# A change to a kernel

A Trainium2 kernel in raw Bass. Each change is traced through the code before it is run; then its result is given, and at the end why.

## The inputs

From the reference program:

~~~python
D_MODEL = 1024
BATCH = 1
SEQ = 512
DEPTH = 2
GRID_W = 64
CTX_LEN = 256
HEAD_DIM = 64
NA_HEADS = 8
NA_WIN_H = 8
NA_WIN_W = 16
GQA_Q_HEADS = 8
GQA_KV_HEADS = 2
GQA_REP = GQA_Q_HEADS // GQA_KV_HEADS
NA_WIDTH = NA_HEADS * HEAD_DIM
GQA_Q_WIDTH = GQA_Q_HEADS * HEAD_DIM
GQA_KV_WIDTH = GQA_KV_HEADS * HEAD_DIM
IN_SIZES = (NA_WIDTH, NA_WIDTH, NA_WIDTH, GQA_Q_WIDTH, GQA_KV_WIDTH, GQA_KV_WIDTH, D_MODEL, D_MODEL)
IN_COLS = sum(IN_SIZES)
IN_SPLITS = tuple(int(v) for v in np.cumsum(IN_SIZES)[:-1])
D_FF = -(-(8 * D_MODEL) // (3 * 256)) * 256
Q_BLOCK = 128
ROPE_THETA = 10000.0
EPS = 1e-6
SCALE = HEAD_DIM ** -0.5
DEPTH_2 = 1
CHUNK = 64
PLE_DIM = 256
D_MIX = D_MODEL
D_CONV = D_MIX // 2
D_LRU = D_MIX - D_CONV
CONV_HEADS = 8
LRU_HEADS = 8
LRU_HEAD_DIM = D_LRU // LRU_HEADS
CONV_WIDTH = 31
LRU_CONV_WIDTH = 4
LRU_C = 8.0
N_GROUPS = 4
EXPERTS_PER_GROUP = 8
N_EXPERTS = N_GROUPS * EXPERTS_PER_GROUP
TOP_K = 2
D_EXPERT = D_MODEL // 2
ROUTE_BLOCK = 128
def setup_inputs(seed=0):
    out = dict(first_inputs(seed))
    for name, value in second_inputs(seed + 1).items():
        if name != "x":
            out[name + "_2"] = value
    return out
def setup_inputs(seed=0):
    import zlib
    import numpy as np
    out = dict(_drawn_inputs(seed))
    spreads = {}
    factors = {'norm1': 4.526,
     'na_rpb': 4.149,
     'q_gain': 8.0,
     'k_gain': 8.0,
     'conv_dw_b_2': 2.967,
     'conv_ln_b_2': 3.854,
     'lru_b_r_2': 8.0,
     'lru_b_i_2': 13.361,
     'b_group_2': 4.986,
     'b_expert_2': 5.378,
     'g_ple_2': 7.754,
     'g_ple_proj_2': 2.884}
    for name, (base, spread) in spreads.items():
        noise = np.random.default_rng([zlib.crc32(name.encode()), seed]).standard_normal(out[name].shape)
        drawn = base * np.exp(spread * noise) if base else spread * noise
        out[name] = __import__('jax').numpy.asarray(drawn.astype(out[name].dtype))
    for name, factor in factors.items():
        out[name] = (out[name] * factor).astype(out[name].dtype)
    return out
~~~

## The kernel

This version passes the check below. Parts that the changes do not touch are left out, as marked.

~~~python
import concourse.bass as bass
from concourse import mybir
from contextlib import ExitStack
import numpy as np
P = 128
D = 1024
KD = D // P
NL, NC = 512, 256
T = NL + NC
LAYERS = 2
FF = 2816
KF = FF // P
# ... lines 13 to 19 left out
FFQ = (6, KH - 6)
# ... lines 21 to 43 left out
SCALED = {}
for _kind, _t in MIX_HALVES:
    for _name in {"g": "g", "v": "su", "x": "x", "l": "l"}[_kind]:
        SCALED[_name, _t] = len(SCALED) + 1
# ... lines 48 to 80 left out
EVICTS = {"na": "AV", "ctx": "V", "gqa": "VAV"}
# ... lines 82 to 95 left out
TAPS, LTAPS = 31, 4
SHORT_AT, RECURRENCE_AT = 12, 27
PE_CONV = (3,)
# ... lines 99 to 102 left out
def build(nc, stream, vecs, consts, xT, ctxT, bias, experts, router, router_b, lru_w, w_ple, pT, w_gate, out):
# ... lines 104 to 110 left out
    with es:
        def sb(name, shape):
            return es.enter_context(nc.sbuf_tensor(name, shape, fp32))
        def sem(name):
            return es.enter_context(nc.semaphore(name))
# ... lines 116 to 133 left out
        UW = at("second_block", 14336, 28160)
        h2_parts = at("h2_parts", 4096, 2 * KD * NL, f32r)
        both_norms = at("both_norms", 16512, 8 * NL)
        mix_scratch = at("mix_scratch", 12288, 4 * NL)
# ... lines 138 to 162 left out
        def view(t, at, *shape):
            n = int(np.prod(shape))
            ap = t[:, at:at + n]
            return ap.rearrange("p (a b) -> p a b", b=shape[-1]) if len(shape) == 2 else ap
        HS = [view(h_parts, i * KD * T, KD, T) for i in range(2)]
        SR = [view(BR, i * 2 * D, 2, D) for i in range(2)]
        KU = view(BR, 256, 5, T)
        KL = [view(kn_low, 0, 4, T)[:, t, :] for t in range(4)] + [kg_low[:, :]]
        KNA, Y = view(B, 0, 4, T), view(B, 3072, 8, T)
        QNA, QG = view(B, 3072, 4, T), view(B, 6144, 4, T)
        KG = view(B, 9216, 1, T)
        V = view(B, 9984, 6, 640)
        RAWH, SQH, NGH, CGH = (view(B, 13824 + i * 1536, 2, T) for i in range(4))
        PBN, PTN = view(B, 13824, 3, 512), view(B, 15360, 2, 1024)
        VS, BIAS = view(B, 17408, 3, 512), view(B, 19200, 4, 768)
        PTG, PBG = view(B, 13824, 2, 2 * T), view(B, 19200, 3, T)
        YS2 = [view(y_parts, i * KD * T, KD, T) for i in range(2)]
        M = Y
        MS2 = YS2
        RAW, SQ, CG = view(B, 0, 2, T), view(B, 1536, 2, T), view(B, 3072, 2, T)
        NG = SQ
        TM = view(B, 4608, 4, T)
        GS = [view(g_parts, i * KH * T, KH, T) for i in range(2)]
# ... lines 186 to 192 stand in the diff
        MIX = [view(mix_up, 0, KD, NL), view(mix_low, 0, KD, NL)]
        ps = [es.enter_context(nc.psum_tensor(f"ps{i}", [P, 1024], fp32)) for i in range(4)]
        ident = cst[:, 0:128]
        onesm = cst[:, CST["ones"]:CST["ones"] + P]
# ... lines 197 to 203 left out
        def vcol(name, i=0, n=1):
            return vec[:, VEC[name] + i:VEC[name] + i + n]
# ... lines 206 to 221 left out
        lo_done = sem("both_parts_ready")
        h_sum = sem("h_odd_tiles")
        h_hi, h_lov, h_lop = sem("h_upper"), sem("h_lower_even"), sem("h_lower_odd")
        y_hi, y_lo = sem("y_or_m_upper"), sem("y_or_m_lower")
# ... lines 226 to 231 stand in the diff
        scaled, sig_ok, gl_ok, xr_t = sem("halves_scaled"), sem("conv_gates_ready"), sem("lru_gelu_ready"), sem("short_taps")
        mix_hi = sem("mixed_upper_ready")
        mix_lo, mix_loc = sem("lru_mixed_lower"), sem("conv_mixed_lower")
        v_t, v_k = sem("v_turned"), sem("v_kept")
# ... lines 236 to 255 left out
        UC = view(UW, 0, 4, TAPS - 1 + NL)
        XL = view(UW, 2176, 4, LTAPS - 1 + NL)
        GL = view(UW, 4240, 4, NL)
        CV = view(UW, 6288, 4, NL)
        XR = view(UW, 8336, 4, NL)
        LA = view(UW, 10384, 4, NL)
        LU = view(UW, 12432, 4, NL)
# ... lines 263 to 270 stand in the diff
        SEL, SELG, SELT, GH = (scr[:, 1024 + 512 * i:1536 + 512 * i] for i in range(4))
        GT = view(scr, 3072, 4, 2 * CAP)
        mp = m_parts.rearrange("p (a b) -> p a b", b=T)
        PICK = mp[:, 0, 0:NL]
        YP = [mp[:, 2 + 2 * i:4 + 2 * i, 0:NL] for i in range(2)]
        WP = view(scr, 5120, 2, D)
        PTT = view(scr, 7168, 2, NL)
        SGM = UW[:, 27648:28160]
        EB = view(UW, 8192, KD, NL)
        EQ = view(UW, 14336, KD, NL)
        PG = view(UW, 12288, 2, NL)
        RE = UW[:, 13312:13824]
# ... lines 283 to 295 left out
        wb_in, wb_zero = sem("lru_weights_in"), sem("lru_weights_zeroed")
# ... lines 297 to 299 left out
        conv_t = sem("conv_taps")
        conv_p, conv_k, conv_kp = sem("conv_products"), sem("conv_kept"), sem("conv_product_kept")
        diag, lconv = sem("diagonals"), sem("short_conv_ready")
# ... lines 303 to 422 left out
        def _(pe):
# ... lines 424 to 436 left out
            def product(s, parts, nt, per=0, i=0, tile=0, start=True, stop=True, ready=None):
                pe.wait_ge(lo_done, per * i + splits(s))
                last_k = CHUNKS[s // 2] - 1
                for k in range(last_k + 1):
                    if ready:
                        ready(k)
                    for a, b in pieces(nt):
                        for n, (x, y) in enumerate(((0, 0), (0, 1), (1, 0))):
                            last = nc.tensor.matmul(ps[s % 2][:, a:b], part(x, s)[:, k, :], parts[y][:, tile + k, a:b],
                                                    start=start and k == 0 and n == 0,
                                                    stop=stop and k == last_k and n == 2)
                last.then_inc(steps, 1)
            def h_tile(n):
                return lambda k: pe.wait_ge((h_lov, h_lop)[k % 2], 4 * n + k // 2 + 1)
            kept = []
# ... lines 452 to 485 left out
            for l in range(LAYERS):
# ... lines 487 to 536 left out
                NP = len(pairs)
# ... lines 538 to 616 left out
                for i in range(NP + 2):
                    ready = range(len(EVICTS[kind(pairs[i - 1])])) if 1 <= i <= NP else []
# ... lines 619 to 635 left out
                def merge_round(i):
                    for j in range(4):
                        for half in range(2):
# ... lines 639 to 642 left out
                            else:
                                tile = 0 if j == 1 else 4
                                first = isinstance(i, int) and half == 0
                                product(s, YS2, nt, 8, i, tile,
                                        ready=(lambda k: pe.wait_ge(y_lo, 16 * l + tile + k + 1)) if first else None)
# ... lines 648 to 651 left out
                for j in range(8):
                    wait_half(s0 + j)
                    product(s0 + j, MS2, nt, ready=(lambda k: pe.wait_ge(y_lo, 16 * l + 9 + k)) if j == 0 else None)
                spread_sum(2 * l + 1, nt)
                for hf in range(2):
                    s0 = 2 * SLOT0[l, f"ffn_in{hf}"]
                    def ffn_in_slots(j0, j1, i=0):
                        for j in range(2 * j0, 2 * j1):
                            half_free(s0 + j, 4, i)
                            product(s0 + j, HS, nt, 4, i, ready=h_tile(2 * l + 1) if hf == 0 and j == 0 else None)
# ... lines 662 to 666 left out
                    def ffn_out_round(i):
                        for j in range(4):
# ... lines 669 to 671 left out
                            product(s0 + j, GS, nt, 4, i, FFQ[0] * (j // 2), start=j < 2, stop=j >= 2,
                                    ready=(lambda k: pe.wait_ge(gs_lo, done + FFQ[0] * (j // 2) + k + 1)) if first else None)
# ... lines 674 to 676 left out
            def feature_sums():
                pe.wait_ge(both_sums, 16)
                for x in range(2):
                    for c in range(4):
                        last = nc.tensor.matmul(ps[2][:, 4 * x + c:4 * x + c + 1], SUMS[:, x, c * P:(c + 1) * P],
                                                onesm[:, 0:1], start=True, stop=True)
                last.then_inc(both_ms, 1)
            def spread_both():
                pe.wait_ge(both_diag, 2)
# ... lines 686 to 691 stand in the diff
                for j in range(8):
                    t, g = j // 2, j % 2
                    if g == 0:
                        pe.wait_ge(lconv, t + 1)
# ... lines 696 to 698 left out
                    nc.tensor.matmul(bank, WB[:, g, t, :], XR[:, t, :], start=True, stop=True).then_inc(gpe, 1)
            def convolve(n):
                t = PE_CONV[n]
                pe.wait_ge(scaled, SCALED["u", t])
# ... lines 703 to 709 stand in the diff
                pe.wait_ge(conv_k, 3)
                pe.wait_ge(conv_kp, 1)
                for t in range(4):
                    last = nc.tensor.matmul(ps[2][:, 0:NL], onesm, CV[:, t, :], start=t == 0, stop=t == 3)
# ... lines 714 to 716 left out
                    pe.wait_ge(lns, t + 1)
                    last = nc.tensor.matmul(ps[3][:, 0:NL], onesm, TH[:, t, :], start=t == 0, stop=t == 3)
                last.then_inc(lnm, 1)
            s0 = 2 * SLOT0[2, "w_in2"]
# ... lines 721 to 731 stand in the diff
                if j == 13:
                    conv_mean()
                if j == 14:
                    conv_variance()
            s0 = 2 * SLOT0[2, "w_out2"]
            for j in range(8):
                s = s0 + j
                wait_half(s)
                product(s, MIX, NL, ready=(lambda k: pe.wait_ge((mix_lo, mix_loc)[k // 4], k % 4 + 1)) if j == 0 else None)
# ... lines 741 to 748 left out
            for c in range(3):
                if c < 2:
                    wait_half(2 * N_STREAM + c)
                for k in range(KD):
                    last = nc.tensor.transpose(ps[c][:, k * P:(k + 1) * P], H[:, k, c * P:(c + 1) * P], ident)
# ... lines 754 to 763 left out
            for k in range(KD):
                last = nc.tensor.transpose(ps[0][:, k * P:(k + 1) * P], H[:, k, 3 * P:4 * P], ident)
# ... lines 766 to 872 left out
        def _(act):
# ... lines 874 to 882 left out
            def keep_mod(n):
                act.wait_ge(steps, 2 * n + 2)
                act.activation(mrow[:, :], ps[3][:, 512:768], ACT.Copy).then_inc(mod_kept, 1)
# ... lines 886 to 898 left out
            def root(n, nt):
                act.wait_ge(ms_ready, n + 1)
                act.activation(rms[:, 0:nt // P], ps[2][:, 0:nt // P], ACT.Sqrt, bias=epsc[:, 0:1]).then_inc(rooted, 1)
            def upper_h(l, which, nt):
                n = 2 * l + which
                for k in range(KD):
                    act.wait_ge(normed, 8 * n + k + 1)
                    for kind, (a, b) in enumerate(((0, NL), (NL, nt))):
                        if a == b:
                            continue
                        dst = TM[:, k % 4, a:b] if k % 2 else HS[0][:, k, a:b]
                        last = act.activation(dst, TM[:, k % 4, a:b], ACT.Identity,
                                              bias=mod[:, 48 * l + 24 * which + k, kind:kind + 1])
# ... lines 912 to 933 left out
            for l in range(LAYERS):
# ... lines 935 to 943 left out
                def keep_head(t):
# ... lines 945 to 950 left out
                    act.activation(RAWH[:, t % 2, 0:nt], ps[s % 2][:, 0:nt], ACT.Copy).then_inc(evac["A"], 1)
                    act.wait_ge(evac["A"], evacuated("A", s))
                    act.activation(SQH[:, t % 2, 0:nt], RAWH[:, t % 2, 0:nt], ACT.Square).then_inc(g_sq, 1)
                def root_head(t):
# ... lines 955 to 957 left out
                    act.activation(SQH[:, t % 2, 0:nt], ps[2][:, 0:nt], ACT.Sqrt, bias=epsc[:, 0:1]).then_inc(g_rt, 1)
                def keep_v_features(j, s):
# ... lines 960 to 966 left out
                    act.activation(RAWH[:, (j + 1) % 2, 0:T], ps[s % 2][:, 0:T], ACT.Copy).then_inc(evac["A"], 1)
# ... lines 968 to 983 left out
                for j in range(4):
                    step_done(s + j)
                    act.activation(KNA[:, j, :], ps[(s + j) % 2][:, 0:T], ACT.Copy).then_inc(evac["A"], 1)
# ... lines 987 to 1000 left out
                NP = len(pairs)
                g0 = G0[l]
                slot = SLOT0[l, "mod_rest"]
                def upper_k(t):
                    src = KNA[:, t, :] if t < 4 else KG[:, 0, :]
                    act.activation(KU[:, t, :], src, ACT.Copy).then_inc(k_hi, 1)
                def keep_turned(i, groups):
                    for n in groups:
                        j = GROUP0[g0 + i] + n
                        if GROUP_BY[j] == "A":
                            act.wait_ge(s_tr, j + 1)
                            act.activation(p_turned(g0 + i)[:, 512 * n:512 * n + 512],
                                           ps[2][:, 512 * (j % 2):512 * (j % 2) + 512], ACT.Copy).then_inc(s_pt["A"], 1)
                def soften(i, half):
# ... lines 1015 to 1021 left out
                    act.activation(p_rows(u)[:, 0:width(pairs[i])], ps[half][:, score_cols(g)], ACT.Exp,
                                   bias=small[:, 0, u % 8:u % 8 + 1], scale=-1.0 if kind(pairs[i]) == "na" else 1.0,
# ... lines 1024 to 1027 left out
                for i in range(NP + 2):
                    ready = range(len(EVICTS[kind(pairs[i - 1])])) if 1 <= i <= NP else []
# ... lines 1030 to 1053 left out
                for k in range(KD):
                    act.activation(YS2[0][:, k, 0:nt], Y[:, k, 0:nt], ACT.Copy).then_inc(y_hi, 1)
# ... lines 1056 to 1072 left out
                for k in range(KD):
                    act.wait_ge(merged, 8 * l + k + 1)
                    act.activation(MS2[0][:, k, 0:nt], M[:, k, 0:nt], ACT.Copy).then_inc(y_hi, 1)
# ... lines 1076 to 1080 left out
                for hf in range(2):
                    s0 = 2 * SLOT0[l, f"ffn_in{hf}"]
                    done = (2 * l + hf) * KH
                    def hidden(j0, j1, i=0):
                        for j in range(j0, j1):
# ... lines 1086 to 1093 left out
                            if isinstance(i, int):
                                dst, src = GS[0][:, j, 0:nt], RAW[:, j % 2, 0:nt]
                            else:
                                dst, src = GS[0][:, ds(2 * i + j, 1), 0:nt], RAW[:, j % 2:j % 2 + 1, 0:nt]
                            act.activation(dst, src, ACT.Copy).then_inc(gs_hi, 1)
# ... lines 1099 to 1105 left out
                    else:
                        for j in range(16):
# ... lines 1108 to 1110 left out
                            elif j % 4 >= 2:
# ... lines 1112 to 1115 left out
            def raw(i):
                s = s0 + i
                upper(s + 2)
                act.wait_ge(steps, s + 1)
                if i >= 4:
                    kind, t = MIX_HALVES[i - 4]
                    act.wait_ge(scaled, SCALED[{"g": "u", "v": "u", "x": "x", "l": "l"}[kind], t])
                act.activation(RW[:, i % 4, :], ps[s % 2][:, 0:NL], ACT.Copy).then_inc(evac["A"], 1)
            def conv_gate(i):
                act.wait_ge(scaled, SCALED[MIX_HALVES[i]])
                act.activation(RW[:, i % 4, :], RW[:, i % 4, :], ACT.Sigmoid).then_inc(sig_ok, 1)
# ... lines 1127 to 1132 stand in the diff
            act.wait_ge(both_v, 1)
            act.activation(small[:, 2, 0:4], small[:, 1, 0:4], ACT.Sqrt, bias=epsc[:, 0:1]).then_inc(both_root, 1)
            raw(1)
            act.wait_ge(both_spread, 1)
            act.activation(RS, ps[2][:, 0:NL], ACT.Copy).then_inc(rs_kept, 1)
# ... lines 1138 to 1147 stand in the diff
            conv_gate(10)
            for j in range(8):
                t, g = j // 2, j % 2
# ... lines 1151 to 1156 stand in the diff
                act.activation(TH[:, t, :], LA[:, t, :], ACT.Tanh, scale=lam8[:, 6, t:t + 1]).then_inc(lth, 1)
            for t in range(4):
                act.wait_ge(lth, t + 1)
                act.activation(LA[:, t, :], LA[:, t, :], ACT.Exp, scale=lam8[:, 7, t:t + 1]).then_inc(lexp, 1)
            for n, t in enumerate(PE_CONV):
                act.wait_ge(conv_p, TAPS * (n + 1))
                act.activation(CV[:, t, :], ps[n][:, NL:2 * NL], ACT.Identity, bias=vcol("conv_b", t)).then_inc(conv_kp, 1)
            raw(12)
# ... lines 1165 to 1167 left out
            raw(13)
            lru_gelu(0)
            for t in range(4):
                act.wait_ge(lnc, t + 1)
                act.wait_ge(lscan, t + 1)
                act.activation(TH[:, t, :], CV[:, t, :], ACT.Square).then_inc(lns, 1)
            raw(14)
            lru_gelu(1)
            raw(15)
# ... lines 1177 to 1179 left out
            act.activation(LNR, ps[3][:, 0:NL], ACT.Sqrt, bias=epsc[:, 0:1], scale=2.0).then_inc(lnr, 1)
            for t in range(4):
                act.wait_ge(ylru, t + 1)
                act.activation(in_blocks(MIX[0][:, t, :]), in_grid(LH[:, t, :]), ACT.Copy).then_inc(mix_hi, 1)
            for t in range(4):
                act.wait_ge(lnn, t + 1)
                act.activation(CV[:, t, :], CV[:, t, :], ACT.Silu, scale=vcol("ln_g", t), bias=vcol("ln_b", t))\
                   .then_inc(yconv, 1)
                act.wait_ge(yconv, t + 1)
                act.activation(in_blocks(MIX[0][:, 4 + t, :]), in_grid(CV[:, t, :]), ACT.Copy).then_inc(mix_hi, 1)
# ... lines 1190 to 1193 left out
            for c in range(4):
# ... lines 1195 to 1199 left out
                for q in range(2):
                    act.activation(token_part(0, c, q), ps[c % 3][:, 512 * q:512 * q + 512].rearrange("p (a b) -> p a b", a=2),
                                   ACT.Copy).then_inc(htk_a, 1)
            act.wait_ge(r_ok, 1)
            total = act.value_load(total_i[0:1, 0:1], min_val=PAIRS, max_val=PAIRS * (NL // CAP))
            def gathered(half, n):
                act.wait_ge(m_xg, 2 * n + (half - 1))
                act.activation(XT[:, half, :], ps[0][:, 512 * half:512 * half + 512], ACT.Copy).then_inc(m_xt, 1)
            def keep_tokens(n):
                act.wait_ge(m_tt, 2 * n)
                act.activation(scr[:, 512:1024], ps[0][:, 512:1024], ACT.Copy).then_inc(m_xga, 1)
            def slot_weights(n):
                act.wait_ge(m_selt, n)
                act.activation(SELT, ps[3][:, 0:512], ACT.Copy, accum_out=wslot[:, 0:1]).then_inc(m_w, 1)
# ... lines 1214 to 1217 left out
            with act.Fori(0, total) as i:
# ... lines 1219 to 1222 left out
                act.activation(scr[:, 3072:3584], ps[3][:, 512:1024], ACT.Copy).then_inc(m_gk, 1)
# ... lines 1224 to 1233 left out
            for m in range(KD):
                squares(5, NL, [m])
                act.wait_ge(e_pe, m + 1)
                act.activation(EB[:, m, :], ps[m % 2][:, 0:NL], ACT.Copy).then_inc(e_k, 1)
# ... lines 1238 to 1240 left out
            act.activation(RE, ps[3][:, 0:NL], ACT.Sqrt, bias=epsc[:, 0:1]).then_inc(e_rt, 1)
# ... lines 1242 to 1251 left out
        def _(pool):
# ... lines 1253 to 1278 left out
            def head_cos(l, t):
# ... lines 1280 to 1283 left out
                if t == 4 or l == 0:
                    dst = QG[:, t, NL:T] if t < 4 else KG[:, 0, NL:T]
                    nc.gpsimd.tensor_copy(dst, NGH[:, t % 2, NL:T])
                nc.gpsimd.tensor_tensor(CGH[:, t % 2, 0:NL], NGH[:, t % 2, 0:NL], cosT, ALU.mult).then_inc(g_cos, 1)
            def sum_both(m):
                for x in range(2):
# ... lines 1290 to 1293 left out
                    else:
                        pool.wait_ge(both_sums, 2 * m - 1 + x)
                        nc.gpsimd.tensor_tensor(SUMS[:, x, :], SUMS[:, x, :], sq, ALU.add).then_inc(both_sums, 1)
            def load_bias(l, h):
                pool.dma_start(BIAS[:, h % 4, :], bias[l, h]).then_inc(bias_in[h % 4], 16)
            for l in range(LAYERS):
# ... lines 1300 to 1315 left out
                NP = len(pairs)
                g0 = G0[l]
                def query_parts(i):
                    na, t, qb = pairs[i]
                    g = g0 + i
                    src = (QNA if na else QG)[:, t, qb * P:(qb + 1) * P]
                    if g >= 2:
                        pool.wait_ge(s_sc, 2 * g - 2)
                    nc.gpsimd.tensor_copy(q_parts[:, g % 2, :], src).then_inc(q_hi, 1)
# ... lines 1325 to 1355 left out
                for hf in range(2):
# ... lines 1357 to 1366 left out
                    else:
                        for j in range(16):
# ... lines 1369 to 1372 left out
                            elif j % 4 >= 2:
                                sum_both(2 * (j // 4) + j % 2)
                            if j >= 14:
                                lower(s0 + j + 2)
            s0 = 2 * SLOT0[2, "w_in2"]
            pool.wait_ge(steps, s0)
# ... lines 1379 to 1390 stand in the diff
                pool.wait_ge(rs_kept, 1)
                half = RW[:, i % 4, :]
                if i == 4:
                    nc.gpsimd.memset(XL[:, :, 0:LTAPS - 1], 0.0)
                if kind in "gl":
                    nc.gpsimd.tensor_tensor(half, half, RS, ALU.mult).then_inc(scaled, 1)
                elif kind == "x":
                    nc.gpsimd.tensor_tensor(in_grid(XL[:, t, LTAPS - 1:LTAPS - 1 + NL]), in_blocks(half), in_blocks(RS),
                                            ALU.mult).then_inc(scaled, 1)
                else:
                    gate_half = RW[:, (i - 1) % 4, :]
                    pool.wait_ge(sig_ok, (1, 2, 4, 3)[t])
                    nc.gpsimd.tensor_tensor(gate_half, gate_half, RS, ALU.mult).then_inc(scaled, 1)
                    pool.wait_ge(scaled, SCALED["s", t])
                    nc.gpsimd.tensor_tensor(in_grid(UC[:, t, TAPS - 1:TAPS - 1 + NL]), in_blocks(half), in_blocks(gate_half),
                                            ALU.mult).then_inc(scaled, 1)
            def finish_x(m):
                pool.wait_ge(rs_kept, 2)
                pool.wait_ge(y2_lo, 8)
                nc.gpsimd.tensor_tensor(X[:, m, 0:NL], X[:, m, 0:NL], RS1, ALU.mult).then_inc(xr_ok, 1)
# ... lines 1411 to 1423 stand in the diff
                        pool.dma_start(WB[lo:lo + HD, g, j // 2, lo:lo + HD], lru_w[g, j]).then_inc(wb_in, 16)
                if 4 <= j < 12:
                    finish_x(j - 4)
            scale_half(15)
# ... lines 1428 to 1439 left out
        def _(dve):
            def rstd(n, nt):
# ... lines 1442 to 1445 left out
                nc.vector.tensor_tensor(NGS[n][:, 1, 0:nt].rearrange("p (c n) -> p c n", n=P),
                                        ident[:, None, :].to_broadcast([P, c, P]),
                                        rms[:, 0:c, None].to_broadcast([P, c, P]), ALU.mult).then_inc(rstd_ok, 1)
                dve.wait_ge(spread, n + 1)
            def times_rstd(n, nt):
# ... lines 1451 to 1455 left out
                def lower_h(k):
                    dve.wait_ge(h_hi, 8 * n + k + 1)
                    for kind, a, b in kinds():
                        last = nc.vector.scalar_tensor_tensor(out=HS[1][:, k, a:b], in0=TM[:, k % 4, a:b],
                                                              scalar=mod[:, 48 * l + 24 * which + k, kind:kind + 1],
                                                              in1=HS[0][:, k, a:b].bitcast(fp32), op0=ALU.add,
# ... lines 1462 to 1474 left out
            def mod_add(l, m0, m1, last=True):
                for kind in range(2):
                    nc.vector.tensor_tensor(mod[:, 48 * l + m0:48 * l + m1, kind],
                                            ps[3][:, 768 + 96 * l + 2 * m0 + kind:768 + 96 * l + 2 * m1:2],
                                            vcol(f"b_mod{l}", m0, m1 - m0), ALU.add).then_inc(mod_sum, 1)
                modc[0] += 2
                dve.wait_ge(mod_sum, modc[0])
            def mod_gain(l, which):
                for kind in range(2):
                    a = 48 * l + 24 * which + 8
                    ins = nc.vector.scalar_tensor_tensor(out=amod[:, 2 * l + which, :, kind], in0=mod[:, a:a + 8, kind],
                                                         scalar=1.0, in1=vcol(f"norm{which + 1}{l}", 0, 8),
                                                         op0=ALU.add, op1=ALU.mult)
                    ins.then_inc(mod_ready, 1) if kind else None
            dve.wait_ge(inputs, 32)
            nc.vector.tensor_tensor(fg[:, :], vcol("final_norm", 0, KD), vcol("g_mix", 0, KD), ALU.mult).then_inc(small_q, 1)
            for l in range(LAYERS):
                nc.vector.tensor_scalar(qg8[:, l:l + 1], vcol(f"q_gain{l}"), QSCALE, None, ALU.mult).then_inc(small_q, 1)
# ... lines 1493 to 1498 left out
            for l in range(LAYERS):
# ... lines 1500 to 1514 left out
                def rope_head(t):
                    g = 5 * l + t
                    dve.wait_ge(g_rot, g + 1)
                    dst = QG[:, t, 0:NL] if t < 4 else KG[:, 0, 0:NL]
                    nc.vector.tensor_tensor(dst, ps[3][:, 0:NL], sinT, ALU.mult).then_inc(g_sin, 1)
                    dve.wait_ge(g_sin, g + 1)
                    dve.wait_ge(g_cos, g + 1)
                    nc.vector.tensor_tensor(dst, dst, CGH[:, t % 2, 0:NL], ALU.add).then_inc(g_q, 1)
# ... lines 1523 to 1528 left out
                NP = len(pairs)
# ... lines 1530 to 1541 left out
                def largest(i, half):
# ... lines 1543 to 1549 left out
                    if kind(pairs[i]) == "na":
# ... lines 1551 to 1554 left out
                        nc.vector.tensor_tensor_reduce(out=xs, in0=xs, in1=bias_rows(h, qb), scale=-1.0, scalar=3e38,
                                                       op0=ALU.add, op1=ALU.min, accum_out=top).then_inc(s_mx, 1)
# ... lines 1557 to 1559 left out
                for i in range(NP + 2):
                    ready = range(len(EVICTS[kind(pairs[i - 1])])) if 1 <= i <= NP else []
# ... lines 1562 to 1589 left out
                def products(i):
                    for j in (1, 3):
                        for half in range(2):
# ... lines 1593 to 1595 left out
                            if isinstance(i, int):
                                tile, src, gate = M[:, 2 * i + half, 0:nt], ps[half][:, 0:nt], RAW[:, half, 0:nt]
                                mine = SQ[:, half, 0:nt]
                            else:
                                tile, src = M[:, ds(2 * i + half, 1), 0:nt], ps[half][:, None, 0:nt]
                                gate, mine = RAW[:, half:half + 1, 0:nt], SQ[:, half:half + 1, 0:nt]
                            nc.vector.tensor_tensor(tile if j == 1 else mine, src, gate, ALU.mult).then_inc(evac["V"], 1)
                            if j == 3:
                                dve.wait_ge(evac["V"], ev("V", s, 8, i))
                                nc.vector.tensor_tensor(tile, tile, mine, ALU.add).then_inc(merged, 1)
# ... lines 1606 to 1621 left out
                for hf in range(2):
                    s0 = 2 * SLOT0[l, f"ffn_in{hf}"]
                    done = (2 * l + hf) * KH
                    def hidden(j0, j1, i=0):
                        for j in range(j0, j1):
# ... lines 1627 to 1632 left out
                            if isinstance(i, int):
                                dst, hi = GS[1][:, j, 0:nt], GS[0][:, j, 0:nt]
                            else:
                                dst, hi = GS[1][:, ds(2 * i + j, 1), 0:nt], GS[0][:, ds(2 * i + j, 1), 0:nt]
                                g = RAW[:, j % 2:j % 2 + 1, 0:nt]
                            nc.vector.tensor_tensor(dst, g, hi.bitcast(fp32), ALU.subtract).then_inc(gs_lo, 1)
# ... lines 1639 to 1642 left out
                    for j in range(4):
                        for half in range(2):
                            update(s0 + 4 * j + 2 + half, 40, 2 * j + half)
                            if l == 1 and hf == 1:
                                m = 2 * j + half
                                dve.wait_ge(y2_hi, m + 1)
                                nc.vector.scalar_tensor_tensor(out=H2[1][:, m, :], in0=X[:, m, 0:NL], scalar=fg[:, m:m + 1],
                                                               in1=H2[0][:, m, :].bitcast(fp32), op0=ALU.mult,
                                                               op1=ALU.subtract).then_inc(y2_lo, 1)
            links = [0]
            def link(ins):
                links[0] += 1
                ins.then_inc(chain, 1)
                dve.wait_ge(chain, links[0])
            def plain_norm(n, name):
                rstd(n, NL)
                for k in range(KD):
                    nc.vector.scalar_tensor_tensor(out=H[:, k, 0:NL], in0=X[:, k, 0:NL], scalar=vcol(name, k),
                                                   in1=ps[2][:, 0:NL], op0=ALU.mult, op1=ALU.mult).then_inc(h2, 1)
            lam = vcol("lam", 0, 4)
# ... lines 1663 to 1666 left out
            def diagonals(x, inverse):
                nc.vector.tensor_tensor(DIAG[:, x, :].rearrange("p (c n) -> p c n", n=P),
                                        ident[:, None, :].to_broadcast([P, 4, P]),
# ... lines 1670 to 1680 left out
            link(nc.vector.tensor_scalar(L(2), L(1), 2.0, None, ALU.add))
# ... lines 1682 to 1685 left out
            for odd in range(15, 1, -2):
                link(nc.vector.scalar_tensor_tensor(out=L(4), in0=L(4), scalar=1.0 / odd, in1=L(3), op0=ALU.add, op1=ALU.mult))
            link(nc.vector.scalar_tensor_tensor(out=L(4), in0=L(4), scalar=1.0, in1=L(2), op0=ALU.add, op1=ALU.mult))
            link(nc.vector.tensor_scalar(L(5), lam, -1.0, 0.0, ALU.mult, ALU.max))
            link(nc.vector.scalar_tensor_tensor(out=L(5), in0=L(4), scalar=2.0, in1=L(5), op0=ALU.mult, op1=ALU.add))
            link(nc.vector.tensor_scalar(L(6), L(5), 8.0, None, ALU.mult))
            nc.vector.tensor_scalar(L(7), L(5), -8.0, None, ALU.mult).then_inc(r_lam, 1)
            taps, kept = [0], [0]
# ... lines 1694 to 1733 stand in the diff
                dve.wait_ge(lexp, t + 1)
                link(nc.vector.tensor_tensor(LH[:, t, :], LA[:, t, :], LA[:, t, :], ALU.mult))
                nc.vector.scalar_tensor_tensor(out=TH[:, t, :], in0=LH[:, t, :], scalar=1.0, in1=TH[:, t, :],
                                               op0=ALU.add, op1=ALU.mult).then_inc(lm2, 1)
                link(nc.vector.tensor_tensor(LU[:, t, :], LU[:, t, :], XR[:, t, :], ALU.mult))
            for t in range(4):
                dve.wait_ge(lsq, t + 1)
                link(nc.vector.tensor_tensor(LU[:, t, :], LU[:, t, :], TH[:, t, :], ALU.mult))
                nc.vector.tensor_tensor_scan(LH[:, t, :], LA[:, t, :], LU[:, t, :], 0.0, ALU.mult, ALU.add).then_inc(lscan, 1)
            dve.wait_ge(lnm, 1)
            for t in range(4):
                nc.vector.scalar_tensor_tensor(out=CV[:, t, :], in0=ps[2][:, 0:NL], scalar=-2.0, in1=CV[:, t, :],
                                               op0=ALU.mult, op1=ALU.add).then_inc(lnc, 1)
# ... lines 1747 to 1751 left out
            link(nc.vector.reciprocal(LNR, LNR))
            for t in range(4):
                dve.wait_ge(lns, t + 1)
                nc.vector.tensor_tensor(CV[:, t, :], CV[:, t, :], LNR, ALU.mult).then_inc(lnn, 1)
            for t in range(4):
                dve.wait_ge(mix_hi, 4 + t + 1)
                nc.vector.tensor_tensor(in_blocks(MIX[1][:, 4 + t, :]), in_grid(CV[:, t, :]),
                                        in_blocks(MIX[0][:, 4 + t, :].bitcast(fp32)), ALU.subtract).then_inc(mix_loc, 1)
            for m in range(KD):
# ... lines 1761 to 1763 left out
                nc.vector.scalar_tensor_tensor(out=X[:, m, 0:NL], in0=X[:, m, 0:NL], scalar=vcol("final_norm", m),
                                               in1=ps[s % 2][:, 0:NL], op0=ALU.mult, op1=ALU.add).then_inc(evac["V"], 1)
# ... lines 1766 to 1800 left out
            nc.vector.tensor_tensor(mask, OH1, OH2, ALU.add).then_inc(r_mask, 1)
# ... lines 1802 to 1861 left out
            nc.vector.tensor_scalar(two, two, -float(CAP), None, ALU.add).then_inc(m_add, 4)
# ... lines 1863 to 1871 left out
            with dve.Fori(0, total) as i:
# ... lines 1873 to 1880 left out
                for m in range(KD):
                    dve.wait_ge(m_sc, 8 * i + (m + 1))
                    nc.vector.tensor_tensor(X[:, m, 0:NL], scatter_bank(m), X[:, m, 0:NL], ALU.add).then_inc(m_add, 1)
# ... lines 1884 to 1893 left out
            for m in range(KD):
# ... lines 1895 to 1897 left out
                nc.vector.tensor_tensor(X[:, m, 0:NL], X[:, m, 0:NL], PG[:, m % 2, :], ALU.add).then_inc(x_upd, 1)
# ... lines 1899 to 1951 left out
    for name, src in (("g_mix", "g_mix"), ("conv_b", "conv_dw_b"), ("ln_g", "conv_ln_g"), ("ln_b", "conv_ln_b"),
                      ("conv_w", "conv_dw_w"), ("lru_w", "lru_conv_w"), ("lru_b", "lru_conv_b"), ("b_r", "lru_b_r"),
                      ("b_i", "lru_b_i"), ("lam", "lru_lambda"), ("g_ffn", "g_ffn"), ("g_ple", "g_ple"),
                      ("g_proj", "g_ple_proj")):
# ... lines 1956 to 2017 left out
~~~

## The check

Each version is built for the chip and then run in the instruction-level simulator with its race detector on. The run must end, and the outputs must be finite and agree with the reference within bounds. A version can fail by a data race, a semaphore race, a deadlock, NaN or inf, wrong values, a read of memory that it has not written, or a refusal by the build. The simulator fills memory that was never written with NaN and refuses most reads of bytes that still belong to an earlier tile.

## Change 1, to the kernel above

~~~diff
--- before.py
+++ after.py
@@ -186,7 +186,8 @@
         NG2, CG2 = view(UW, 24576, 2, T), view(UW, 26112, 2, T)
         NG3, CG3 = view(mix_norm, 0, 2, T), view(mix_norm, 2 * T, 2, T)
         SUMS, SQP, DIAG = (view(both_norms, a * NL, n, NL) for a, n in ((0, 2), (2, 4), (6, 2)))
-        RS, RS1, CVB, LNR = (mix_scratch[:, i * NL:(i + 1) * NL] for i in range(4))
+        RS, RS1, CVB0, LNR = (mix_scratch[:, i * NL:(i + 1) * NL] for i in range(4))
+        CVB = (CVB0, LNR)
         RW = view(UW, 18576, 4, NL)
         H = view(h_plain, 0, KD, T)
         H2 = [view(h2_parts, i * KD * NL, KD, NL) for i in range(2)]
@@ -226,6 +227,7 @@
         gs_hi, gs_lo = sem("hidden_upper"), sem("hidden_lower")
         k_hi, k_lo, q_hi, q_lo = sem("keys_upper"), sem("keys_lower"), sem("queries_upper"), sem("queries_lower")
         y2_hi, y2_lo = sem("x_times_gains_upper"), sem("x_times_gains_lower")
+        tap_a = sem("first_taps")
         both_sq, both_sums, both_ms = sem("both_squares"), sem("both_squares_summed"), sem("both_mean_squares")
         both_root, both_v, both_diag = sem("both_rooted"), sem("second_mean_square"), sem("both_rstd_ready")
         both_spread, rs_kept, xr_ok = sem("both_rstd_spread"), sem("both_rstd_kept"), sem("x_rooted")
@@ -263,8 +265,7 @@
         LH = view(UW, 14480, 4, NL)
         TH = view(UW, 16528, 4, NL)
         WB = UW[:, 23040:24064].rearrange("p (g t n) -> p g t n", g=2, t=4)
-        DG = UW[:, 21504:23040].rearrange("p (i n) -> p i n", n=P)
-        NDG = 12
+        DG = [view(UW, 4240, 16, P)[:, c, :] for c in range(16)] + [view(UW, 20624, 15, P)[:, c, :] for c in range(15)]
         MR = UW[:, 0:12 * SLOT].rearrange("p (q n) -> p q n", n=SLOT)
         XG = view(scr, 0, KD, 2 * CAP)
         XT = H[:, 6:8, 0:NL]
@@ -686,6 +687,13 @@
                 for x in range(2):
                     last = nc.tensor.matmul(ps[2][:, NL * x:NL * x + NL], ones1, DIAG[:, x, :], start=True, stop=True)
                 last.then_inc(both_spread, 1)
+            def first_tiles(k):
+                pe.wait_ge(y2_lo, k + 1)
+                if k == KD - 1:
+                    feature_sums()
+            def before_last(k):
+                if k == KD - 1:
+                    spread_both()
             def lru_gates():
                 pe.wait_ge(wb_in, 16 * 16)
                 pe.wait_ge(rs_kept, 2)
@@ -703,7 +711,7 @@
                 for d in range(TAPS):
                     c = n * TAPS + d
                     pe.wait_ge(diag, c + 1)
-                    nc.tensor.matmul(ps[n][:, NL:2 * NL], DG[:, c % NDG, :], UC[:, t, d:d + NL], start=d == 0,
+                    nc.tensor.matmul(ps[n][:, NL:2 * NL], DG[c], UC[:, t, d:d + NL], start=d == 0,
                                      stop=d == TAPS - 1).then_inc(conv_p, 1)
             def conv_mean():
                 pe.wait_ge(gact, 8)
@@ -721,11 +729,7 @@
             for j in range(16):
                 s = s0 + j
                 wait_half(s)
-                product(s, H2, NL, ready=(lambda k: pe.wait_ge(y2_lo, k + 1)) if j == 0 else None)
-                if j == 0:
-                    feature_sums()
-                if j == 1:
-                    spread_both()
+                product(s, H2, NL, ready=(first_tiles, before_last)[j] if j < 2 else None)
                 if j == 11:
                     lru_gates()
                     convolve(0)
@@ -1127,6 +1131,21 @@
             def lru_gelu(t):
                 act.wait_ge(scaled, SCALED["l", t])
                 act.activation(in_grid(GL[:, t, :]), in_blocks(RW[:, (12 + t) % 4, :]), ACT.Gelu_apprx_tanh).then_inc(gl_ok, 1)
+            def diagonal(c):
+                t, d = PE_CONV[c // TAPS], c % TAPS
+                act.activation(DG[c], ident, ACT.Copy, scale=vcol("conv_w", 4 * d + t)).then_inc(diag, 1)
+            def first_taps(t):
+                act.wait_ge(scaled, SCALED["u", t])
+                act.activation(CV[:, t, :], UC[:, t, 0:NL], ACT.Identity, scale=vcol("conv_w", t), bias=vcol("conv_b", t))\
+                   .then_inc(tap_a, 1)
+                if t == 2:
+                    act.wait_ge(conv_k, 1)
+                act.activation(CVB[t % 2], UC[:, t, 1:1 + NL], ACT.Copy, scale=vcol("conv_w", 4 + t)).then_inc(tap_a, 1)
+            def first_short_taps():
+                for t in range(4):
+                    act.wait_ge(scaled, SCALED["x", t])
+                    act.activation(XR[:, t, :], XL[:, t, 0:NL], ACT.Identity, scale=vcol("lru_w", t), bias=vcol("lru_b", t))\
+                       .then_inc(tap_a, 1)
             raw(0)
             act.wait_ge(both_ms, 1)
             act.activation(small[:, 0, 0:4], ps[2][:, 0:4], ACT.Sqrt, bias=epsc[:, 0:1]).then_inc(both_root, 1)
@@ -1138,10 +1157,17 @@
             act.activation(RS1, ps[2][:, NL:2 * NL], ACT.Copy).then_inc(rs_kept, 1)
             conv_gate(0)
             raw(2)
+            first_taps(0)
             raw(3)
             conv_gate(2)
             for i in range(4, 10):
                 raw(i)
+                for c in range(6 * (i - 4), min(6 * (i - 3), TAPS)):
+                    diagonal(c)
+                if i == 4:
+                    first_taps(1)
+                if i == 8:
+                    first_short_taps()
             conv_gate(8)
             raw(10)
             raw(11)
@@ -1151,6 +1177,7 @@
                 act.wait_ge(gpe, j + 1)
                 act.activation((LA, LU)[g][:, t, :], ps[2 + (j % 4) // 2][:, 512 * (j % 2):512 * (j % 2) + 512],
                                ACT.Sigmoid, bias=vcol(("b_r", "b_i")[g], t)).then_inc(gact, 1)
+            first_taps(2)
             act.wait_ge(r_lam, 1)
             for t in range(4):
                 act.wait_ge(gact, 2 * t + 1)
@@ -1379,12 +1406,6 @@
             nc.gpsimd.memset(UC[:, :, 0:TAPS - 1], 0.0)
             nc.gpsimd.memset(WB, 0.0).then_inc(wb_zero, 1)
             pool.wait_ge(wb_zero, 1)
-            def diagonal(c):
-                t, d = PE_CONV[c // TAPS], c % TAPS
-                if c >= NDG:
-                    pool.wait_ge(conv_p, c - NDG + 1)
-                nc.gpsimd.tensor_scalar(DG[:, c % NDG, :], ident, vcol("conv_w", 4 * d + t), None, ALU.mult)\
-                    .then_inc(diag, 1)
             def scale_half(i):
                 kind, t = MIX_HALVES[i]
                 pool.wait_ge(evac["A"], evacuated("A", s0 + i))
@@ -1411,13 +1432,9 @@
             for j in range(16):
                 if j == 12:
                     scale_half(11)
-                    for c in range(NDG, TAPS * len(PE_CONV)):
-                        diagonal(c)
                 lower(s0 + j + 2)
                 if j and j != 12:
                     scale_half(j - 1)
-                if j < NDG:
-                    diagonal(j)
                 if j < 8:
                     lo = (j % 2) * HD
                     for g in range(2):
@@ -1694,40 +1711,33 @@
             def convolve(t, first, last):
                 for d in range(first, last):
                     src, w = UC[:, t, d:d + NL], vcol("conv_w", 4 * d + t)
-                    dst = (CV[:, t, :], CVB)[d % 2]
-                    if d == 0:
-                        dve.wait_ge(scaled, SCALED["u", t])
-                        ins = nc.vector.tensor_scalar(dst, src, w, vcol("conv_b", t), ALU.mult, ALU.add)
-                    elif d == 1:
-                        if kept[0]:
-                            dve.wait_ge(conv_k, kept[0])
-                        ins = nc.vector.tensor_scalar(dst, src, w, None, ALU.mult)
+                    dst = (CV[:, t, :], CVB[t % 2])[d % 2]
+                    if d < 4:
+                        dve.wait_ge(tap_a, (1, 3, 9)[t] + d % 2)
                     else:
                         dve.wait_ge(conv_t, taps[0] - 1)
-                        ins = nc.vector.scalar_tensor_tensor(out=dst, in0=src, scalar=w, in1=dst, op0=ALU.mult, op1=ALU.add)
-                    ins.then_inc(conv_t, 1)
+                    nc.vector.scalar_tensor_tensor(out=dst, in0=src, scalar=w, in1=dst, op0=ALU.mult, op1=ALU.add)\
+                        .then_inc(conv_t, 1)
                     taps[0] += 1
                 if last == TAPS:
                     dve.wait_ge(conv_t, taps[0])
-                    nc.vector.tensor_tensor(CV[:, t, :], CV[:, t, :], CVB, ALU.add).then_inc(conv_k, 1)
+                    nc.vector.tensor_tensor(CV[:, t, :], CV[:, t, :], CVB[t % 2], ALU.add).then_inc(conv_k, 1)
                     kept[0] += 1
             def short_convolution():
-                for e in range(LTAPS):
+                for e in range(1, LTAPS):
                     for t in range(4):
-                        w = vcol("lru_w", 4 * e + t)
-                        if e == 0:
-                            dve.wait_ge(scaled, SCALED["x", t])
-                            ins = nc.vector.tensor_scalar(XR[:, t, :], XL[:, t, 0:NL], w, vcol("lru_b", t), ALU.mult, ALU.add)
+                        if e == 1:
+                            dve.wait_ge(tap_a, 4 + t + 1)
                         else:
-                            dve.wait_ge(xr_t, 4 * (e - 1) + t + 1)
-                            ins = nc.vector.scalar_tensor_tensor(out=XR[:, t, :], in0=XL[:, t, e:e + NL], scalar=w,
-                                                                 in1=XR[:, t, :], op0=ALU.mult, op1=ALU.add)
-                        ins.then_inc(xr_t if e < LTAPS - 1 else lconv, 1)
-            convolve(0, 0, TAPS)
-            convolve(1, 0, 16)
+                            dve.wait_ge(xr_t, 4 * (e - 2) + t + 1)
+                        nc.vector.scalar_tensor_tensor(out=XR[:, t, :], in0=XL[:, t, e:e + NL], scalar=vcol("lru_w", 4 * e + t),
+                                                       in1=XR[:, t, :], op0=ALU.mult, op1=ALU.add)\
+                            .then_inc(xr_t if e < LTAPS - 1 else lconv, 1)
+            convolve(0, 2, TAPS)
+            convolve(1, 2, 16)
             short_convolution()
             convolve(1, 16, TAPS)
-            convolve(2, 0, TAPS)
+            convolve(2, 2, TAPS)
             dve.wait_ge(gact, 8)
             dve.wait_ge(lconv, 4)
             for t in range(4):
~~~

### Trace

1. Hunks in order.
 - `CVB` becomes the pair `(CVB0, LNR)`, both in `mix_scratch`.
 - A new semaphore `tap_a` is added.
 - `DG` becomes 31 separate tiles, 16 at `UW` 4240 and 15 at `UW` 20624. `NDG` is gone.
 - PE gets `first_tiles` and `before_last`. `feature_sums` and `spread_both` move inside products s0 and s0+1, and both write `ps[2]`.
 - PE `convolve` reads `DG[c]`.
 - ACT gains `diagonal` (inc `diag`), `first_taps` and `first_short_taps` (inc `tap_a`), called between `raw` calls and after the gates.
 - Pool loses `diagonal` and its `conv_p` waits.
 - DVE loses taps 0 and 1 and short tap 0. It waits on `tap_a`, and the `conv_t` and `xr_t` counts shrink.

2. `CVB`. `mix_scratch` holds 4*512 words, so `LNR` is words 1536 to 2048. Tile t=0 uses CVB0, t=1 uses LNR and t=2 uses CVB0. Can t=2 overwrite CVB0 while t=0 still reads it? ACT does `if t == 2: act.wait_ge(conv_k, 1)`, and `conv_k` reaches 1 on the add that reads CVB0 for t=0. Closed. Can the later variance root overwrite LNR while t=1 needs it? `conv_mean` waits `conv_k` 3 before the variance exists, and the Sqrt into LNR follows the variance matmuls. Closed.

3. `DG` placement. The first 16 tiles are `UW` 4240 to 6288, exactly `GL` (4*512). The other 15 are 20624 to 22544. `RW` ends at 18576+2048 = 20624 and `WB` starts at 23040, so neither is touched. The printed views of this phase (UC, XL to 4236, CV from 6288, XR, LA, LU, LH, TH) leave both ranges free apart from GL.

4. Does anything else alias those words? If `at` takes an offset and a length in words, as the printed numbers suggest (h2_parts 4096+8192 = 12288, mix_scratch 12288+2048 = 14336), then UW starts at 14336 and `both_norms` at 16512 is UW 2176 to 6272. SQP is then UW 3200 to 5248 and DIAG is 5248 to 6272. So DG tiles 0 to 7 lie on part of SQP, and tiles 7 to 15 lie on DIAG. This needs an order.

5. The first `diagonal` comes after `raw(4)` on ACT. ACT has by then passed `act.wait_ge(both_ms, 1)`. PE increments that after `pe.wait_ge(both_sums, 16)`, so every Pool read of SQP is over. ACT has also passed `act.wait_ge(both_spread, 1)`, attached to the last matmul reading DIAG. The Trainium skill states that matmuls complete in program order, so the first DIAG read is over too. The overlap closes at those two waits. Other overlays from earlier layers lie behind `steps` of s0+5, which `raw(4)` awaits. The omitted allocation lines do not show them, and nothing printed keeps one live.

6. End of DG life: does `lru_gelu` write GL while PE still reads the tiles? On ACT, `act.wait_ge(conv_p, TAPS * (n + 1))`, that is 31, comes before `raw(12)`, and `lru_gelu(0)` comes after `raw(13)`. Closed.

7. Count of diagonals: i=4 gives 0 to 5, i=5 gives 6 to 11, i=8 gives 24 to 29, and i=9 gives `range(30, 31)`. That is 31 increments, and PE waits `diag` c+1 up to 31. Each tile is written once, so the removed ring wait `conv_p, c - NDG + 1` has nothing left to protect.

8. PE hunk. Product s0 accumulates in `ps[0]` over k = 0..7. At k=7 `first_tiles` waits `y2_lo` 8, then calls `feature_sums`, whose `start=True` matmuls go to `ps[2]`. A start clears bits only in its own bank, so the open group in `ps[0]` survives. The same holds for `spread_both` within s0+1 in `ps[1]`.

9. Does the move make a cycle? `feature_sums` needs `both_sums` 16 from Pool, whose printed `sum_both` calls belong to the last ffn_out round, ahead of its `pool.wait_ge(steps, s0)`. `spread_both` needs `both_diag` 2. That comes from DVE after the two roots, which ACT issues after `raw(0)` (steps s0+1, product s0 complete) and before `raw(1)`, the first ACT item that needs product s0+1. No cycle. The old readers of the `feature_sums` columns are ahead of `both_diag` as before; its exact DVE lines are left out but unchanged.

10. Order of halves. The gate calls 0, 2, 8, 10 and `(1, 2, 4, 3)[t]` give g0 v0 g1 v1 x0..x3 g3 v3 g2 v2 l0..l3. `SCALED` is then u0=3, u1=6, x0..x3=7..10, g3=11, u3=13, g2=14, u2=16.

11. New ACT waits against Pool, which runs `lower(s0 + j + 2)` and then `scale_half(j - 1)`. `first_taps(0)` needs scaled 3, from `scale_half(1)` at Pool j=2, after `lower(s0+4)`. `raw(2)` calls `upper(s + 2)` = `upper(s0+4)` before `first_taps(0)`, and `conv_gate(0)` has supplied `sig_ok` 1. `first_taps(1)` needs 6, from j=4 after `lower(s0+6)`; `raw(4)` has run and `sig_ok` is 2. `first_short_taps` needs 10, from `scale_half(7)` at j=8 after `lower(s0+10)`; `raw(8)` has run. Each closes with no slack beyond the call just before it.

12. `first_taps(2)` needs 16. At Pool j=12 `scale_half(11)` runs before `lower(s0+14)`, so it does not need `raw(12)`. It needs `sig_ok` 4, from `conv_gate(10)`, already issued. `conv_k` 1 comes from DVE's first tile, done before the short convolution that the gates needed. No cycle.

13. `tap_a` counts, ACT only: first_taps(0) 1,2; first_taps(1) 3,4; short taps 5..8; first_taps(2) 9,10. DVE waits `(1, 3, 9)[t] + d % 2`: t=0 waits 1 and 2, t=1 waits 3 and 4, t=2 waits 9 and 10. `4 + t + 1` gives 5..8. All match. The reads of UC and XL on DVE are ordered through ACT's own `scaled` waits.

14. `conv_t`: t=0 d=4 has `taps[0]` = 2 and waits 1, the d=2 step on the same buffer. t=1 d=4 has 31 and waits 30, its d=2 step. After the short convolution, d=16 has 43 and waits 42, the d=14 step. t=0 ends at 29 before the add. Correct.

15. `xr_t`: e=1 and e=2 give 8 increments. e=2 waits t+1 and e=3 waits 4+t+1, each the same t one tap back. `lconv` still gets 4. PE's `lru_gates` reads XR after it.

16. Gates chain: ACT waits `gpe`, PE waits `lconv`, and DVE needs `tap_a` up to 8, all issued on ACT before the gates. The convolution on PE needs diag 31 and scaled 13, both earlier. No cycle.

17. Operand legality. ACTIVATE takes scale and bias as per-partition operands, in SBUF, fp32, and all new outputs are SBUF. `ACT.Copy` with a column scale carries no tensor bias; the Trainium skill says scale may be a `[128,1]` pointer. `ident` and `vec` come from the loads that DVE awaits with `inputs` 32, and ACT follows DVE many times before this point. The taps are unchanged: tap 0 with bias, tap 1 plain, even and odd chains added at the end.

18. No fault was found. The riskiest new access is DG over the DIAG words, closed by `act.wait_ge(both_spread, 1)`. What remains open is limited to omitted allocation lines and the builder's view of a Copy with a column scale. The forecast is a pass.

Verdict before the run: it passes the check (chance of passing: 87 in 100).

### Result

The version passed the check. It also gave the right result on a Trainium2 chip.

## Why change 1 passed

A near version failed with a data race:

~~~text
RaceCondition: Single-core race (core 0)
WRITE(second_block) without proper synchronization with prior op WRITE(second_block) that updates lru_weights_in to 16, but this WRITE only waited on lru_weights_in >= 0. The prior op is SDMA packets on SWDGE queue 0 (qPoolDynamic) engines 0,1,2,3,4,5,6,7,8,9,10,11,12,13,14,15 (#16 on engine 0).
Prior Instruction I-16008 :  PL DMACopy out=[dt.float32@second_block_set+23040:[[28160, 64], [1, 64]]] in=[dt.float32@lru_w_set:[[64, 64], [1, 64]]] queue=qPoolDynamic mode=Copy oob_is_err=True cce_op=AluOpType.bypass single_packet=False ant_dge_precooked=False  update:S[lru_weights_in]+=16
[cut]
~~~

From that version to this one (the hunks that bear on the fault; 4 others are left out):

~~~diff
--- before.py
+++ after.py
@@ -266,6 +266,5 @@
         TH = view(UW, 16528, 4, NL)
         WB = UW[:, 23040:24064].rearrange("p (g t n) -> p g t n", g=2, t=4)
-        NDG = 30
-        DG = view(UW, 20624, NDG, P)
+        DG = [view(UW, 4240, 16, P)[:, c, :] for c in range(16)] + [view(UW, 20624, 15, P)[:, c, :] for c in range(15)]
         MR = UW[:, 0:12 * SLOT].rearrange("p (q n) -> p q n", n=SLOT)
         XG = view(scr, 0, KD, 2 * CAP)
@@ -1135,7 +1134,5 @@
             def diagonal(c):
                 t, d = PE_CONV[c // TAPS], c % TAPS
-                if c >= NDG:
-                    act.wait_ge(conv_p, c - NDG + 1)
-                act.activation(DG[:, c % NDG, :], ident, ACT.Copy, scale=vcol("conv_w", 4 * d + t)).then_inc(diag, 1)
+                act.activation(DG[c], ident, ACT.Copy, scale=vcol("conv_w", 4 * d + t)).then_inc(diag, 1)
             def first_taps(t):
                 act.wait_ge(scaled, SCALED["u", t])
~~~

The riskiest thing is where the 31 `diagonal` tiles lie in `UW`, because ACT now writes them early, with no wait on the gate weights' DMAs. The line that keeps it right is `DG = [view(UW, 4240, 16, P)...] + [view(UW, 20624, 15, P)...]`. It covers words 4240 to 6288, which is `GL`, unused until `lru_gelu`, and 20624 to 22544, between the end of `RW` (20624) and `WB` (23040).

The near version had `DG = view(UW, 20624, NDG, P)` with `NDG = 30`, which reaches 20624 + 3840 = 24464 and so runs through all of `WB` (23040 to 24064). Tiles 18 to 26 hit it. The message names I-16008, the Pool DMA of `lru_w` to `second_block_set+23040`, and a later write that waited only on `lru_weights_in >= 0`. The second instruction is cut. It is likely ACT's `diagonal(18)`, words 22928 to 23056, since no printed ACT line waits on `wb_in`; in the printed lines only `lru_gates` waits on it, on PE.

The deciding rule comes from the code and the message: a write to words that an earlier DMA writes must be ordered after that DMA, as by a wait on the DMA's semaphore, or must not share words. The earlier ring, 21504 to 23040, ended exactly at `WB`.

The trace in hindsight. The forecast was right. Step 3 decided it: it counts the second range to 22544 and sets it below `WB` at 23040, which rules out the very overlap the near version had. Step 18 names another access, DG over DIAG, as riskiest; step 5 closes that soundly with `both_spread`.

Step 4 rests on a guess about `at`, and says "if"; step 5 on left-out allocation lines; step 10 takes the half order from the gate calls, since `MIX_HALVES` is not printed; step 17 on unprinted loads of `vec` and `ident`. The build and run settle the doubts in step 18: the omitted overlays raise no race in the simulator, and the builder accepts Copy with a column scale. The chip also gave the right result.

To carry over. When a buffer inside a hand-laid block is enlarged or its writer moves to another engine, add up its end address and compare it with every neighbouring view. If a DMA fills one of those words, check that the new writer waits on that DMA or that the ranges do not meet.
